# A change to a kernel

A Trainium2 kernel in Tile. Each change is traced through the code before it is run; then its result is given, and at the end why.

## The inputs

From the reference program:

~~~python
D_MODEL = 1024
BATCH = 1
SEQ = 256
DEPTH = 2
CHUNK = 64
MEM_LEN = 256
HEAD_GROUP = 64
A_WIDTH = 384
B_WIDTH = 320
C_WIDTH = 320
MIX_WIDTH = A_WIDTH + B_WIDTH + C_WIDTH
N_MIX_GROUPS = MIX_WIDTH // HEAD_GROUP
C_GROUPS = C_WIDTH // HEAD_GROUP
A_KERNEL = 31
B_KERNEL = 3
GMLP_BLOCK = 128
PROJ_WIDTH = 2 * A_WIDTH + 3 * B_WIDTH + 2 * C_WIDTH
X_HEADS = 4
X_HEAD_DIM = D_MODEL // X_HEADS
D_FF = 2816
N_EXPERTS = 8
TOP_K = 2
D_EXPERT = 3584
N_DENSE = (DEPTH + 1) // 2
N_MOE = DEPTH // 2
EPS = 1e-6
HEAD_DIM = 64
N_HEADS_A = 8
N_HEADS_B = 8
N_KV_HEADS_B = 2
DILATED_BRANCHES = ((128, 1), (512, 4), (2048, 16))
WINDOW_B = 128
REL_BUCKETS = 32
REL_MAX_DIST = 1024
N_REL_HEADS = N_HEADS_A + N_HEADS_B
D_ATTN_IN = (3 * N_HEADS_A + N_HEADS_B + 2 * N_KV_HEADS_B) * HEAD_DIM
D_ATTN_OUT = (N_HEADS_A + N_HEADS_B) * HEAD_DIM
RWKV_HEAD = 64
RWKV_HEADS = D_MODEL // RWKV_HEAD
DECAY_LORA = 64
AAA_LORA = 64
GATE_LORA = 128
D_FF_2 = 4 * D_MODEL
NORM_EPS = 1e-6
def setup_inputs(seed=0):
    out = dict(first_inputs(seed))
    for name, value in second_inputs(seed + 1).items():
        if name != "x":
            out[name + "_2"] = value
    return out
def setup_inputs(seed=0):
    import zlib
    import numpy as np
    out = dict(_drawn_inputs(seed))
    spreads = {}
    factors = {'ln_c_g': 3.19,
     'ln_c_b': 2.718,
     'norm_x_g': 7.948,
     'norm_mem_g': 3.091,
     'attn_sink_2': 8.0,
     'rk_gn_b_2': 5.81,
     'rk_w1_2': 2.864,
     'rk_w2_2': 3.247}
    for name, (base, spread) in spreads.items():
        noise = np.random.default_rng([zlib.crc32(name.encode()), seed]).standard_normal(out[name].shape)
        drawn = base * np.exp(spread * noise) if base else spread * noise
        out[name] = __import__('jax').numpy.asarray(drawn.astype(out[name].dtype))
    for name, factor in factors.items():
        out[name] = (out[name] * factor).astype(out[name].dtype)
    return out
~~~

## The kernel

This version passes the check below. Parts that the changes do not touch are left out, as marked.

~~~python
import math
from contextlib import ExitStack, contextmanager
import numpy as np
import concourse.bass as bass
import concourse.tile as tile
from concourse import mybir
F32 = mybir.dt.float32
F32R = mybir.dt.float32r
I32 = mybir.dt.int32
U32 = mybir.dt.uint32
BF16 = mybir.dt.bfloat16
AF = mybir.ActivationFunctionType
OP = mybir.AluOpType
AX = mybir.AxisListType
PSUM = bass.MemoryType.PSUM
P = 128
D = 1024
KD = 8
S = 256
FF = 2816
E = 8
FE = 3584
NEG = -1e30
# ... lines 24 to 65 left out
class Pack:
    def __init__(self):
        self.at, self.parts, self.n = {}, [], 0
    def add(self, name, a):
        a = np.asarray(a, np.float32).reshape(P, -1)
        self.at[name] = (self.n, self.n + a.shape[1])
        self.parts.append(a)
        self.n += a.shape[1]
    def array(self):
        return np.ascontiguousarray(np.concatenate(self.parts, 1))
def constants():
    c = Pack()
    i = np.arange(P)
    c.add("ident", np.eye(P))
    c.add("ones", np.ones((P, P)))
    c.add("before", (i[:, None] < i[None, :]).astype(np.float32))
    c.add("iota", np.broadcast_to(i[None, :], (P, P)))
    g = np.arange(16)
# ... lines 84 to 89 stand in the diff
    n = ((np.abs(d) <= 64) & ok).astype(int) + ((d % 4 == 0) & ok) + ((d % 16 == 0) & ok)
    bias = np.concatenate([np.tile(np.where(n > 0, np.log(np.maximum(n, 1)), NEG), (8, 1)),
                           np.tile(np.where(np.abs(d) <= 128, 0.0, NEG), (8, 1))])
    j = np.arange(64)
    for d in range(2):
        same = i[:, None] // 64 == i[None, :] // 64
        first = (i[:, None] < i[None, :]) if d == 0 else (i[:, None] > i[None, :])
        c0 = math.exp(-0.5)
# ... lines 98 to 103 stand in the diff
def prepare(inp):
    a = {}
    a["x"] = inp["x"].reshape(S, D)
    a["mem"] = inp["mem"].reshape(S, D)
# ... lines 108 to 110 left out
    for L in range(2):
# ... lines 112 to 115 left out
        a[f"xk{L}"] = tiles_by_columns(inp["w_xkv"][L][:, :D])
        a[f"xv{L}"] = np.ascontiguousarray(inp["w_xkv"][L][:, D:])
# ... lines 118 to 142 left out
    a["rk_l1"] = tiles_by_columns(np.concatenate(
        [cat2(inp[f"rk_{n}1_2"][0]) for n in "wag"], 1))
# ... lines 145 to 166 left out
    a["final_g"] = inp["norm_final_g"].reshape(1, D)
    return a, c.at, f.at
ROWS = {"ffn_g": (0, 1024), "ln_c_g": (1024, 1344), "ln_c_b": (1344, 1664), "gmlp_b": (1664, 2304)}
class K:
    def __init__(self, tc, d, cat, fat, ctx):
# ... lines 172 to 174 left out
        pool = lambda name, bufs=1, **kw: ctx.enter_context(tc.tile_pool(name=name, bufs=bufs, **kw))
        self.const = pool("const")
        self.hp = pool("hp")
        self.sm = pool("sm", 3)
        self.dram = pool("dram", 1, space=bass.MemoryType.DRAM)
        self.ps = pool("ps", 1, space=PSUM)
        self.feats = self.const.tile([P, d["feats"].shape[1]], F32, name="feats")
        self.cons = self.const.tile([P, d["consts"].shape[1]], F32, name="cons")
# ... lines 183 to 190 stand in the diff
            yield
    def load_consts(self):
        self.nc.sync.dma_start(self.cons, self.d["consts"])
        self.nc.sync.dma_start(self.feats, self.d["feats"])
    def c(self, name):
        i, j = self.cat[name]
        return self.cons[:, i:j]
    def f(self, name):
        i, j = self.fat[name]
        return self.feats[:, i:j]
    def bank(self, tag="mm", bufs=2, dt=F32):
        return self.ps.tile([P, 512], dt, name="ps_" + tag, tag=tag, bufs=bufs)
    def rsqrt(self, x, n, scale, eps, op=OP.add):
        nc = self.nc
        v, y, q, m = (self.sm.tile([P, n], F32, name="rs_" + a) for a in "vyqm")
        nc.vector.tensor_scalar(v, x, scale, eps, op0=OP.mult, op1=op)
        nc.vector.tensor_scalar(y.bitcast(I32), v.bitcast(I32), -0.5, float(0x5F3759DF),
                                op0=OP.mult, op1=OP.add)
        nc.vector.tensor_scalar(m, v, -0.5, None, op0=OP.mult)
        for _ in range(3):
            if n <= 2:
                for i in range(n):
                    c = slice(i, i + 1)
                    nc.vector.tensor_scalar(q[:, c], y[:, c], y[:, c], m[:, c], op0=OP.mult, op1=OP.mult)
                for i in range(n):
                    c = slice(i, i + 1)
                    nc.vector.tensor_scalar(y[:, c], q[:, c], 1.5, y[:, c], op0=OP.add, op1=OP.mult)
            else:
                nc.vector.tensor_mul(q, y, y)
                nc.vector.tensor_mul(q, q, m)
                nc.vector.scalar_tensor_tensor(y, q, 1.5, y, op0=OP.add, op1=OP.mult)
        return y
    def row_tile(self, name, ap, n, pool=None, tag=None):
        t = (pool or self.row).tile([P, n], F32, name=name, tag=tag or "row")
        self.nc.sync.dma_start(t, bass.AP(tensor=ap.tensor, offset=ap.offset, ap=[[0, P], [1, n]]))
# ... lines 226 to 229 left out
    def weights(self, ap, shape, gain=None):
        nc = self.nc
        m = math.prod(shape[1:])
        st = self.wst.tile([P, 2048], F32, name="wst")
# ... lines 234 to 239 left out
        per = 1024 // m
# ... lines 241 to 264 left out
    def rows(self, name, k0, n, gain=None):
# ... lines 266 to 271 left out
    def product(self, out, terms, start=True, stop=True):
        n = len(terms) * 3
        i = 0
        for lh, ll, rh, rl in terms:
            for a, b in ((lh, rh), (ll, rh), (lh, rl)):
                self.nc.tensor.matmul(out, a, b, start=start and i == 0, stop=stop and i == n - 1,
                                      skip_group_check=True)
# ... lines 279 to 299 left out
        for k0 in range(0, KD, 2):
# ... lines 301 to 311 left out
        for k0, b in self.turned(h, r):
# ... lines 313 to 318 left out
    def proj_T(self, w, xT, t0, n, evac):
        hi, lo = xT
        for i in range(t0, t0 + n, 2):
            c = min(2, t0 + n - i)
            ws = self.cols(w, i, c)
            b = self.bank().rearrange("p (c s) -> p c s", c=2)
            for j in range(c):
                wh, wl = ws[j]
                self.product(b[:, j], [(wh[:, k], wl[:, k], hi[:, k], lo[:, k])
                                       for k in range(wh.shape[1])])
            evac(i, b[:, :c])
    def accs(self):
        return [[self.bank("acc", 4) for _ in range(2)] for _ in range(2)]
    def down(self, acc, xh, xl, w, k0, n, first, last, gain=None):
# ... lines 333 to 341 left out
    def proj(self, w, xT, gain=None):
        hi, lo = xT
        acc = self.accs()
        for k in range(0, KD, 2):
            self.down(acc, lambda j: hi[:, k + j], lambda j: lo[:, k + j], w, k, 2, k == 0, k == KD - 2,
                      None if gain is None else [gain[:, k + j:k + j + 1] for j in range(2)])
        return acc
# ... lines 349 to 353 left out
    def by_group(self, r):
# ... lines 355 to 358 left out
        rT = self.sm.tile([16, S], F32, name="rT", bufs=2)
        nc.scalar.copy(rT, pt[0:16, :S])
        gT = self.c("groups_T").rearrange("p (k c) -> p k c", k=8)
        for k0 in range(0, 8, 2):
# ... lines 363 to 367 left out
    def mixer(self, h, L, filler):
        nc = self.nc
        ctx = ExitStack()
        with ctx:
            mp = ctx.enter_context(self.tc.tile_pool(name=f"mix{L}", bufs=1, reuse_waits="tile"))
# ... lines 373 to 444 left out
            mu = self.sm.tile([P, 2], F32, name="mu")
# ... lines 446 to 520 left out
        kT = pool.tile([P, KD, S], F32, name="kT", tag="kT", bufs=1)
        v = pool.tile([P, 2, D], F32, name="v", tag="v", bufs=1)
        self.proj_T(f"xk{L}", xT, 0, 8, lambda i, b: nc.scalar.copy(kT[:, i:i + 2], b))
        acc = self.proj(f"xv{L}", xT)
# ... lines 525 to 528 left out
    def cross(self, h, kv, L):
        nc = self.nc
        kT, v = kv
        with ExitStack() as ctx:
            mp = ctx.enter_context(self.tc.tile_pool(name=f"cross{L}", bufs=1, reuse_waits="tile"))
# ... lines 534 to 565 left out
        sm = self.sm.tile([P, n], F32, name="smm")
        nc.vector.reduce_max(mx, s, axis=AX.X)
# ... lines 568 to 574 left out
    def ffn(self, h):
        nc = self.nc
        with ExitStack() as ctx:
            mp = ctx.enter_context(self.tc.tile_pool(name="ffn", bufs=2, reuse_waits="tile"))
# ... lines 579 to 591 left out
    def moe(self, h):
        nc = self.nc
        with ExitStack() as ctx:
            mp = ctx.enter_context(self.tc.tile_pool(name="moe", bufs=1, reuse_waits="tile"))
            xn = mp.tile([P, 2, D], F32, name="xn", tag="oh")
# ... lines 597 to 624 left out
            ev = mp.tile([P, 2], F32, name="ev")
# ... lines 626 to 633 left out
            at = mp.tile([P, 2, E], F32, name="at")
            cb = mp.tile([P, 2, E], F32, name="cb")
# ... lines 636 to 718 left out
    def moe_block(self, mp, e, i, x, acc):
# ... lines 720 to 733 left out
        bt = self.bank("tr")
# ... lines 735 to 739 left out
        for k0 in (0, 2):
# ... lines 741 to 749 left out
    def add_normed(self, up, h, acc, g, tag="u"):
# ... lines 751 to 765 left out
    def bias_table(self, pool):
# ... lines 767 to 770 left out
        row = pool.tile([16, 511], F32, name="relrow", tag="as", bufs=3)
        one = pool.tile([32, 511], F32, name="relone", tag="apT", bufs=2)
# ... lines 773 to 776 left out
        scr = self.dram.tile([16, 511], F32, name="relscr")
        nc.sync.dma_start(scr, row)
        m = pool.tile([P, 16, 384], F32, name="biasm")
        nc.sync.dma_start(m, bass.AP(tensor=scr.tensor, offset=scr.offset, ap=[[1, P], [511, 16], [1, 384]]))
        return m
    def attention(self, h):
        nc = self.nc
        with ExitStack() as ctx:
            mp = ctx.enter_context(self.tc.tile_pool(name="att", bufs=1, reuse_waits="tile"))
# ... lines 786 to 790 left out
            kT = mp.tile([P, 5, S], F32, name="akT")
# ... lines 792 to 814 left out
            oT = (self.xp.tile([P, KD, S], F32R, name="ao_h", tag="xT_h"),
                  self.xp.tile([P, KD, S], F32R, name="ao_l", tag="xT_l"))
            for q in range(8):
                if q % 2 == 0:
                    bo = self.bank("acc", 4).rearrange("p (c s) -> p c s", c=2)
                for half in range(2):
# ... lines 821 to 832 left out
                    sm = self.sm.tile([P, 2], F32, name="asm")
# ... lines 834 to 849 left out
                    bt = self.bank("tr")
# ... lines 851 to 863 left out
    def mlp(self, h, L):
        nc = self.nc
        with ExitStack() as ctx:
            mp = ctx.enter_context(self.tc.tile_pool(name=f"mlp{L}", bufs=2, reuse_waits="tile"))
            xT = self.norm_T(h, self.f(f"norm2_{L}2"))
            acc = self.accs()
            for i in range(0, 32, 2):
# ... lines 871 to 874 left out
                self.proj_T(f"mlp1{L}", xT, i, 2, lambda _, b: nc.scalar.activation(r, b, AF.Relu))
                nc.gpsimd.tensor_mul(q, r, r)
                self.split(ah, al, q)
                self.down(acc, lambda j: ah[:, j], lambda j: al[:, j], f"mlp2{L}", i, 2, i == 0, i == 30)
            self.add_normed(mp, h, acc, self.norm2(L, 3))
# ... lines 880 to 899 stand in the diff
                    b = self.bank("tr")
                    for f in range(2):
                        for c in range(4):
                            cs = slice(f * S + c * 64, f * S + c * 64 + 64)
                            for par in range(2):
                                src = slice(64 - 64 * par, 128 - 64 * par)
                                nc.tensor.matmul(b[64 * par:64 * par + 64, cs], y[src, f0 + f, c],
                                                 self.ident[src, src], start=True, stop=True,
# ... lines 908 to 916 stand in the diff
            gn = self.f("norm2_10")
# ... lines 918 to 962 stand in the diff
                    for cc in range(2):
                        src = slice(cc * 64, cc * 64 + 64)
# ... lines 965 to 1003 stand in the diff
        nc.sync.dma_start(a2, self.d["rk_a2"])
        sg = mp.tile([P, 2, D], F32, name="rsg")
        for t in range(2):
            for hf in range(2):
                cl = slice(hf * 512, (hf + 1) * 512)
# ... lines 1009 to 1017 stand in the diff
            nc.tensor.matmul(b[:, :S], a2[d * 64:d * 64 + 64, f * P:(f + 1) * P], aT[d * 64:d * 64 + 64],
# ... lines 1019 to 1029 stand in the diff
                nc.tensor.matmul(b[:, t * S:(t + 1) * S], sg[:, t, f * P:(f + 1) * P], dec,
                                 start=True, stop=True, skip_group_check=True)
            b4 = b.rearrange("p (t x s) -> p t x s", t=2, x=2)
            e1, e2, e3 = (mp.tile([P, S], F32, name=n, bufs=2) for n in ("e1", "e2", "e3"))
            nc.scalar.activation(e1.rearrange("p (t s) -> p t s", t=2), b4[:, :, 0], AF.Exp)
            nc.scalar.activation(e2.rearrange("p (t s) -> p t s", t=2), b4[:, :, 1], AF.Exp)
            nc.scalar.activation(e3.rearrange("p (t s) -> p t s", t=2), b4[:, :, 1], AF.Exp, scale=-1.0)
# ... lines 1037 to 1083 stand in the diff
        x = lp.tile([P, 32, 32], F32, name="lx")
        tmp = lp.tile([P, 1024], F32, name="lt")
# ... lines 1086 to 1091 stand in the diff
            nc.vector.transpose(n[ps].rearrange("p t s -> p (t s)"),
                                nt[ps, :, t0:t0 + 32].rearrange("p q t -> p t q"))
        for s in (range(31) if d == 0 else range(31, 0, -1)):
            ts = slice(s + 1, 32) if d == 0 else slice(0, s)
            js = slice(0, s + 1) if d == 0 else slice(s, 32)
            nt_, nj = ts.stop - ts.start, js.stop - js.start
            tv = tmp[:, :nt_ * nj].rearrange("p (t j) -> p t j", t=nt_)
# ... lines 1099 to 1217 stand in the diff
        nc = tc.nc
        k.load_consts()
        h = k.hp.tile([P, 2, D], F32, name="h")
        nc.sync.dma_start(h, d["x"].rearrange("(t p) c -> p t c", p=P))
        want = lambda *n: stage is None or stage == "all" or stage in n
        with k.dense("a"):
            if want("mix0", "x0", "f0", "mix1", "x1", "moe", "b1", "l0"):
                block1(k, h, want)
            if want("b1", "all"):
                g = k.row_tile("final", d["final_g"], D)
# ... lines 1228 to 1238 left out
def block1(k, h, want):
    tc, nc, d = k.tc, k.nc, k.d
    with ExitStack() as ctx:
        if want("x0", "x1", "b1", "l0"):
            kp = ctx.enter_context(tc.tile_pool(name="kv", bufs=1, reuse_waits="tile"))
# ... lines 1244 to 1279 left out
~~~

## The check

Each version is built for the chip and then run in the instruction-level simulator with its race detector on. The run must end, and the outputs must be finite and agree with the reference within bounds. A version can fail by a data race, a semaphore race, a deadlock, NaN or inf, wrong values, a read of memory that it has not written, or a refusal by the build. The simulator fills memory that was never written with NaN and refuses most reads of bytes that still belong to an earlier tile. Tile gives a tile its slot at its first write; tiles of one tag take their slots in the order in which the code first writes them, while other ready work may be reordered; a deadlock over slots is found when the kernel is built. The race detector takes semaphore waits and drains, with what follows from them, as order. Queue order serves between TensorE's matmuls and transposes, except in the row-tile case below; on another engine it does not order a compute instruction's write after an earlier compute instruction's read, whatever the distance. It also counts as data races, when nothing orders them, two engines on one PSUM bank and 32-partition quadrant, reads included; two matmuls from different row tiles of one tiling mode into one bank and quadrant; and two Pool instructions in which different Q7 cores both read or both write the same 16 partitions, the cores being counted from each operand's start partition. A wait on an engine's compute instruction covers its earlier compute instructions. Most reads of SBUF or PSUM bytes last written under another tensor's name are refused, padding included.

## Change 1, to the kernel above

~~~diff
--- before.py
+++ after.py
@@ -84,6 +84,10 @@
     ind = np.stack([(g[None, :] == 2 * k + i[:, None] // 64) for k in range(8)], 1)
     c.add("groups", ind.astype(np.float32))
     c.add("groups_T", pad_tile(ind.transpose(2, 1, 0).reshape(16, -1).T.astype(np.float32), P).T)
+    ev = np.zeros((P, 16))
+    for par in range(2):
+        ev[np.arange(8) * 2 + par, par * 8 + np.arange(8)] = 1
+    c.add("even", ev)
     d = np.arange(512) - 255
     buckets = (bucket(d)[None, :] == np.arange(32)[:, None]).astype(np.float32)
     ok = np.abs(d) <= 255
@@ -98,6 +102,7 @@
         c.add(f"decay{d}", np.stack([same & ~first, same & ~first & (i[:, None] != i[None, :])], 1) * c0)
         f = (i[:, None] % 64 < j[None, :]) if d == 0 else (i[:, None] % 64 > j[None, :])
         c.add(f"strict{d}", f.astype(np.float32))
+        c.add(f"nstrict{d}", -f.astype(np.float32))
         c.add(f"upto{d}", (f | (i[:, None] % 64 == j[None, :])).astype(np.float32))
     return c, np.concatenate([buckets, bias.astype(np.float32)])[:, 510::-1]
 HEAD_COLS = np.arange(D).reshape(8, 2, 64).transpose(1, 0, 2).reshape(-1)
@@ -183,8 +188,8 @@
         self.ident = self.c("ident")
         self.uid = 0
     @contextmanager
-    def dense(self, name, st=4, wb=5):
-        pool = self.tc.tile_pool
+    def dense(self, name, st=4, wb=5, side=None):
+        pool = lambda **kw: self.tc.tile_pool(side=side, **kw)
         with pool(name="wst" + name, bufs=st, reuse_waits="tile") as self.wst, pool(name="whp" + name, bufs=wb, reuse_waits="tile") as self.whp, \
                 pool(name="wlp" + name, bufs=wb, reuse_waits="tile") as self.wlp, pool(name="xp" + name, bufs=2, reuse_waits="tile") as self.xp, \
                 pool(name="row" + name, bufs=2, reuse_waits="tile") as self.row, pool(name="wk" + name, bufs=1, reuse_waits="tile") as self.wk:
@@ -880,20 +885,38 @@
     def rwkv(self, h):
         nc, tc = self.nc, self.tc
         with ExitStack() as ctx:
-            rp = ctx.enter_context(tc.tile_pool(name="rw", bufs=1, reuse_waits="tile"))
-            rT, kT, kk = (rp.tile([P, KD, S], F32, name=n) for n in ("rT", "rkT", "kk"))
-            vx = rp.tile([P, KD, 4, 64], F32, name="vx")
-            tT = rp.tile([65, 2, S], F32, name="tT")
-            aT = rp.tile([P, S], F32, name="aT")
-            gT = rp.tile([P, 2, S], F32, name="gT")
-            nc.gpsimd.memset(tT[64:65], 1.0)
-            with self.dense("c", 3, 4):
-                self.rwkv_inputs(h, rT, kT, kk, vx, tT, aT, gT)
-            yp = ctx.enter_context(tc.tile_pool(name="ry", bufs=1, reuse_waits="tile"))
-            y = yp.tile([P, KD, 4, 64], F32, name="ry")
-            for d in range(2):
-                self.rwkv_dir(d, rT, kT, kk, vx, tT, aT, gT, y)
-            with self.dense("d"):
+            pool = lambda ctx, name, side, bufs=1: ctx.enter_context(
+                tc.tile_pool(name=name, bufs=bufs, side=side, reuse_waits="tile"))
+            lp = pool(ctx, "rwl", "left")
+            vx = lp.tile([P, KD, 4, 64], F32, name="vx")
+            gT = lp.tile([P, 2, S], F32, name="gT")
+            y = lp.tile([P, KD, 4, 64], F32, name="ry")
+            scr = self.dram.tile([2, 4, P, KD, 448], F32, name="rwscr")
+            with ExitStack() as left:
+                with ExitStack() as right:
+                    rz = pool(right, "rwz", "right")
+                    rT, z0, z1, rk = (rz.tile([P, KD, S], F32, name=n) for n in ("rT", "z0", "z1", "rk"))
+                    tT = rz.tile([65, 2, S], F32, name="tT")
+                    aT = rz.tile([P, S], F32, name="aT")
+                    nc.gpsimd.memset(tT[64:65], 1.0)
+                    with self.dense("c", 3, 4, "right"):
+                        self.rwkv_inputs(h, rT, z0, z1, rk, vx, tT, aT, gT)
+                    cp = pool(left, "rwc", "left")
+                    nt, xt, pc, bon = ([cp.tile(sh, F32, name=f"{n}{d}") for d in range(2)] for n, sh in (
+                        ("nt", [P, KD * 4, 64]), ("xt", [P, KD * 4, 64]), ("pc", [P, KD, 4]), ("bon", [P, KD, 4])))
+                    ip = pool(left, "rwi", "left")
+                    bp = pool(right, "rwb", "right")
+                    for d in range(2):
+                        self.rwkv_blocks(bp, d, rT, z0, z1, rk, tT, aT, nt[d], pc[d], bon[d], scr)
+                        self.rwkv_inverse(ip, d, nt[d], xt[d])
+                with ExitStack() as right:
+                    kp = pool(right, "rwk", "right")
+                    gw = [self.rwkv_gates(kp, d, vx, gT, bon[d], y) for d in range(2)]
+                    st = [None, None]
+                    for i in range(4):
+                        for d in range(2):
+                            st[d] = self.rwkv_chunk(kp, d, i, st[d], scr, xt[d], pc[d], vx, gw[d], y)
+            with self.dense("d", side="right"):
                 yT = (self.xp.tile([P, KD, S], F32R, name="ry_h", tag="xT_h"),
                       self.xp.tile([P, KD, S], F32R, name="ry_l", tag="xT_l"))
                 for f0 in range(0, KD, 2):
@@ -908,9 +931,10 @@
                                                  skip_group_check=True)
                     self.split(yT[0][:, f0:f0 + 2], yT[1][:, f0:f0 + 2], b.rearrange("p (f s) -> p f s", f=2))
                 self.add_normed(self.wk, h, self.proj("rk_o", yT), self.norm2(1, 1))
-    def rwkv_inputs(self, h, rT, kT, kk, vx, tT, aT, gT):
-        nc = self.nc
-        with self.tc.tile_pool(name="rin", bufs=1, reuse_waits="tile") as mp:
+    def rwkv_inputs(self, h, rT, z0, z1, rk, vx, tT, aT, gT):
+        nc = self.nc
+        lo_, hi_ = slice(0, 64), slice(64, 128)
+        with self.tc.tile_pool(name="rin", bufs=1, side="right", reuse_waits="tile") as mp:
             hT = mp.tile([P, KD, S + 2], F32, name="hT")
             nc.gpsimd.memset(hT[:, :, 0:1], 0.0)
             nc.gpsimd.memset(hT[:, :, S + 1:S + 2], 0.0)
@@ -918,45 +942,64 @@
             for k0, b in self.turned(h, self.rms(h)):
                 for k in range(k0, k0 + 2):
                     nc.scalar.activation(hT[:, k, 1:S + 1], b[:, k - k0], AF.Copy, scale=gn[:, k:k + 1])
-            dp = mp.tile([P, KD, S], F32, name="dp")
-            dn = mp.tile([P, KD, S], F32, name="dn")
-            mid = hT[:, :, 1:S + 1]
-            for k0 in (0, 4):
-                ks = slice(k0, k0 + 4)
-                nc.vector.tensor_sub(dp[:, ks], hT[:, ks, 0:S], mid[:, ks])
-                nc.gpsimd.tensor_sub(dn[:, ks], hT[:, ks, 2:S + 2], mid[:, ks])
             mup = self.f("mu_prev").rearrange("p (c k) -> p c k", c=6)
             mun = self.f("mu_next").rearrange("p (c k) -> p c k", c=6)
-            def mixed(c, eng):
+            mu0 = self.sm.tile([P, 6 * KD], F32, name="mu0", bufs=1)
+            nc.vector.tensor_add(mu0, self.f("mu_prev"), self.f("mu_next"))
+            nc.vector.tensor_scalar(mu0, mu0, -1.0, 1.0, op0=OP.mult, op1=OP.add)
+            mu0 = mu0.rearrange("p (c k) -> p c k", c=6)
+            def mixed(c):
                 hi = self.xp.tile([P, KD, S], F32R, name="mx_h", tag="xT_h")
                 lo = self.xp.tile([P, KD, S], F32R, name="mx_l", tag="xT_l")
                 for k0 in range(0, KD, 4):
                     m = mp.tile([P, 4, S], F32, name="mixt", bufs=2)
+                    n = mp.tile([P, 4, S], F32, name="mixn", bufs=2)
                     for k in range(4):
                         q = k0 + k
-                        eng.scalar_tensor_tensor(m[:, k], dp[:, q], mup[:, c, q:q + 1], mid[:, q],
-                                                 op0=OP.mult, op1=OP.add)
-                        eng.scalar_tensor_tensor(m[:, k], dn[:, q], mun[:, c, q:q + 1], m[:, k],
-                                                 op0=OP.mult, op1=OP.add)
+                        nc.scalar.activation(m[:, k], hT[:, q, 1:S + 1], AF.Copy, scale=mu0[:, c, q:q + 1])
+                        nc.gpsimd.tensor_scalar(n[:, k], hT[:, q, 2:S + 2], mun[:, c, q:q + 1], None, op0=OP.mult)
+                    nc.gpsimd.tensor_add(m, m, n)
+                    for k in range(4):
+                        q = k0 + k
+                        nc.vector.scalar_tensor_tensor(m[:, k], hT[:, q, 0:S], mup[:, c, q:q + 1], m[:, k],
+                                                       op0=OP.mult, op1=OP.add)
                     self.split(hi[:, k0:k0 + 4], lo[:, k0:k0 + 4], m)
                 return hi, lo
-            self.proj_T("rk_k", mixed(2, nc.vector), 0, 8, lambda i, b: nc.scalar.copy(kT[:, i:i + 2], b))
-            self.proj_T("rk_r", mixed(0, nc.vector), 0, 8, lambda i, b: nc.scalar.copy(rT[:, i:i + 2], b))
+            kk = mp.tile([P, KD, S], F32, name="kk")
             kg = self.f("k_k")
             grp = self.c("groups").rearrange("p (k g) -> p k g", k=8)
             pg = self.bank("tr")
-            for k in range(KD):
-                sq = mp.tile([P, S], F32, name="ksq", bufs=2)
-                nc.vector.tensor_scalar(kk[:, k], kT[:, k], kg[:, k:k + 1], None, op0=OP.mult)
-                nc.scalar.activation(sq, kk[:, k], AF.Square)
-                for t in range(2):
-                    nc.tensor.matmul(pg[:, t * 16:(t + 1) * 16], sq[:, t * P:(t + 1) * P], grp[:, k],
-                                     start=k + t == 0, stop=k == KD - 1, skip_group_check=True)
+            def ev_k(i, b):
+                nc.scalar.copy(z1[lo_, i:i + 2], b[lo_])
+                nc.scalar.copy(z0[hi_, i:i + 2], b[hi_])
+                for k in (i, i + 1):
+                    sq = mp.tile([P, S], F32, name="ksq", bufs=2)
+                    nc.vector.tensor_scalar(kk[:, k], b[:, k - i], kg[:, k:k + 1], None, op0=OP.mult)
+                    nc.scalar.activation(sq, kk[:, k], AF.Square)
+                    for t in range(2):
+                        nc.tensor.matmul(pg[:, t * 16:(t + 1) * 16], sq[:, t * P:(t + 1) * P], grp[:, k],
+                                         start=k + t == 0, stop=k == KD - 1, skip_group_check=True)
+            self.proj_T("rk_k", mixed(2), 0, 8, ev_k)
             r = self.rsqrt(pg[:, 0:32], 32, 1.0, 1e-30, op=OP.max)
             nc.vector.tensor_scalar(r, r, 1e12, None, op0=OP.min)
             for k0, pb in self.by_group(r):
-                nc.vector.tensor_mul(kk[:, k0:k0 + 2], kk[:, k0:k0 + 2], pb)
-            acc = self.proj("rk_v", mixed(3, nc.vector))
+                ks = slice(k0, k0 + 2)
+                nc.vector.tensor_mul(z0[lo_, ks], kk[lo_, ks], pb[lo_])
+                nc.vector.tensor_mul(z1[hi_, ks], kk[hi_, ks], pb[hi_])
+            rg = self.f("r_k")
+            def ev_r(i, b):
+                nc.scalar.copy(rT[:, i:i + 2], b)
+                for k in (i, i + 1):
+                    for ps, z in ((lo_, z1), (hi_, z0)):
+                        nc.vector.scalar_tensor_tensor(rk[ps, k], b[ps, k - i], rg[ps, k:k + 1], z[ps, k],
+                                                       op0=OP.mult, op1=OP.mult)
+            self.proj_T("rk_r", mixed(0), 0, 8, ev_r)
+            def ev_w(i, b):
+                for d in range(2):
+                    nc.scalar.activation(tT[0:64, d], b[64 * d:64 * d + 64, 0], AF.Tanh)
+            self.proj_T("rk_l1", mixed(1), 0, 1, ev_w)
+            self.proj_T("rk_l1", mixed(4), 1, 1, lambda i, b: nc.scalar.copy(aT, b[:, 0]))
+            acc = self.proj("rk_v", mixed(3))
             for t in range(2):
                 for hf in range(2):
                     a4 = acc[t][hf].rearrange("p (f q v) -> p f q v", f=4, q=2)
@@ -965,39 +1008,11 @@
                         f4 = slice(hf * 4, hf * 4 + 4)
                         nc.scalar.copy(vx[64:128, f4, 2 * t + cc], a4[src, :, 0])
                         nc.vector.tensor_copy(vx[0:64, f4, 2 * t + cc], a4[src, :, 1])
-            def ev_w(i, b):
-                for d in range(2):
-                    nc.scalar.activation(tT[0:64, d], b[64 * d:64 * d + 64, 0], AF.Tanh)
-            self.proj_T("rk_l1", mixed(1, nc.vector), 0, 1, ev_w)
-            self.proj_T("rk_l1", mixed(4, nc.vector), 1, 1, lambda i, b: nc.scalar.copy(aT, b[:, 0]))
-            self.proj_T("rk_l1", mixed(5, nc.vector), 2, 2,
+            self.proj_T("rk_l1", mixed(5), 2, 2,
                         lambda i, b: nc.scalar.activation(gT, b, AF.Sigmoid))
-    def rwkv_dir(self, d, rT, kT, kk, vx, tT, aT, gT, y):
-        nc, tc = self.nc, self.tc
-        with ExitStack() as ctx:
-            cp = ctx.enter_context(tc.tile_pool(name=f"core{d}", bufs=1, reuse_waits="tile"))
-            m1 = cp.tile([P, KD, 4, 2, P], F32, name="m1")
-            m3 = cp.tile([P, KD, 4, 2, P], F32, name="m3")
-            nt = cp.tile([P, KD * 4, 64], F32, name="nt")
-            pc = cp.tile([P, KD, 4], F32, name="pc")
-            bon = cp.tile([P, KD, 4], F32, name="bon")
-            nc.gpsimd.memset(m1[64:128, :, :, 0, 64:128], 0.0)
-            nc.gpsimd.memset(m1[0:64, :, :, 1, 0:64], 0.0)
-            with ExitStack() as c2:
-                self.rwkv_blocks(c2.enter_context(tc.tile_pool(name=f"blk{d}", bufs=1, reuse_waits="tile")),
-                                 d, rT, kT, kk, tT, aT, m1, m3, nt, pc, bon)
-            with ExitStack() as c2:
-                xp = c2.enter_context(tc.tile_pool(name=f"inv{d}", bufs=1, reuse_waits="tile"))
-                xt = xp.tile([P, KD * 4, P], F32, name="xt")
-                nc.gpsimd.memset(xt, 0.0)
-                with tc.tile_pool(name=f"lane{d}", bufs=1, reuse_waits="tile") as lp:
-                    self.rwkv_inverse(lp, d, nt, xt)
-                oo = cp.tile([P, KD, 4, 64], F32, name="oo")
-                self.rwkv_chain(xp, d, m1, m3, xt, pc, vx, oo)
-            with tc.tile_pool(name=f"out{d}", bufs=1, reuse_waits="tile") as op:
-                self.rwkv_out(op, d, oo, vx, bon, gT, y)
-    def rwkv_blocks(self, mp, d, rT, kT, kk, tT, aT, m1, m3, nt, pc, bon):
-        nc = self.nc
+    def rwkv_blocks(self, mp, d, rT, z0, z1, rk, tT, aT, nt, pc, bon, scr):
+        nc = self.nc
+        lo_, hi_ = slice(0, 64), slice(64, 128)
         w2 = mp.tile([65, D], F32, name="w2")
         nc.sync.dma_start(w2, self.d["rk_w2"][d])
         a2 = mp.tile([P, D], F32, name="a2")
@@ -1009,9 +1024,15 @@
                 b = self.bank()
                 nc.tensor.matmul(b, tT[:, d, t * P:(t + 1) * P], w2[:, cl], start=True, stop=True)
                 nc.scalar.activation(sg[:, t, cl], b, AF.Sigmoid)
-        a0, ka, rk = self.f("a0")[:, d * 8:d * 8 + 8], self.f("k_a"), self.f("r_k")
+        a0, ka = self.f("a0")[:, d * 8:d * 8 + 8], self.f("k_a")
         k1 = self.sm.tile([P, KD], F32, name="k1")
         nc.vector.tensor_scalar(k1, ka, -1.0, 1.0, op0=OP.mult, op1=OP.add)
+        f0, f1, g0, g1 = (self.sm.tile([P, KD], F32, name=n) for n in ("zf0", "zf1", "zg0", "zg1"))
+        for ps, (fa, ga), (fk, gk) in ((lo_, (f0, g0), (f1, g1)), (hi_, (f1, g1), (f0, g0))):
+            nc.vector.memset(fa[ps], 1.0)
+            nc.vector.memset(ga[ps], 0.0)
+            nc.vector.tensor_copy(fk[ps], ka[ps])
+            nc.vector.tensor_copy(gk[ps], k1[ps])
         a = mp.tile([P, KD, S], F32, name="ra")
         for f in range(KD):
             b = self.bank()
@@ -1019,11 +1040,10 @@
                              start=True, stop=True)
             nc.scalar.activation(a[:, f], b[:, :S], AF.Sigmoid, bias=a0[:, f:f + 1])
         dec = self.c(f"decay{d}")
-        strict, upto = self.c(f"strict{d}"), self.c(f"upto{d}")
-        grp = self.c("groups")[:, 0:2]
-        pbon = self.bank("acc", 4)
-        ch = lambda t, ps: t.rearrange("p (c s) -> p c s", c=4)[ps]
-        lo_, hi_ = slice(0, 64), slice(64, 128)
+        strict, nstrict, upto = self.c(f"strict{d}"), self.c(f"nstrict{d}"), self.c(f"upto{d}")
+        grp = self.c("groups").rearrange("p (k g) -> p k g", k=8)
+        pbon = self.bank("tr")
+        ch = lambda t: t.rearrange("p (c s) -> p c s", c=4)
         for f in range(KD):
             b = self.bank()
             for t in range(2):
@@ -1037,47 +1057,49 @@
             i0 = 0 if d == 0 else 63
             b5 = b.rearrange("p (t x c s) -> p t x c s", t=2, x=2, c=2)
             nc.scalar.activation(pc[:, f].rearrange("p (t c) -> p t c", t=2), b5[:, :, 0, :, i0], AF.Exp, scale=-1.0)
-            bb, kd, q = (mp.tile([P, S], F32, name=n, bufs=2) for n in ("bb", "kd", "q"))
-            nc.gpsimd.tensor_mul(bb, kk[:, f], a[:, f])
-            nc.gpsimd.tensor_scalar(kd, a[:, f], ka[:, f:f + 1], k1[:, f:f + 1], op0=OP.mult, op1=OP.add)
-            nc.gpsimd.tensor_mul(kd, kd, kT[:, f])
-            nc.gpsimd.tensor_scalar(q, rT[:, f], rk[:, f:f + 1], None, op0=OP.mult)
-            nc.gpsimd.tensor_mul(q, q, kd)
+            mt = mp.tile([P, 4, 448], F32, name="mt", bufs=2)
+            bk = mp.tile([P, 4, 2, 64], F32, name="bk", bufs=2)
+            aw, t0 = ([mp.tile([P, S], F32, name=f"{n}{x}", bufs=2) for x in range(2)] for n in ("aw", "zt"))
+            for x, (z, fx, gx) in enumerate(((z0, f0, g0), (z1, f1, g1))):
+                nc.scalar.activation(aw[x], a[:, f], AF.Identity, scale=fx[:, f:f + 1], bias=gx[:, f:f + 1])
+                nc.gpsimd.tensor_mul(t0[x], z[:, f], e3)
+                nc.vector.tensor_mul(bk[:, :, x], ch(aw[x]), ch(t0[x]))
+            q = mp.tile([P, S], F32, name="q", bufs=2)
+            nc.scalar.activation(q, a[:, f], AF.Identity, scale=ka[:, f:f + 1], bias=k1[:, f:f + 1])
+            nc.gpsimd.tensor_mul(q, q, rk[:, f])
+            nc.tensor.matmul(pbon[0:16, :S], grp[:, f], q, start=f == 0, stop=f == KD - 1, skip_group_check=True)
+            nc.vector.tensor_mul(mt[lo_, :, 0:64], ch(z0[lo_, f]), ch(e1[lo_]))
+            nc.vector.tensor_mul(mt[hi_, :, 64:128], ch(z1[hi_, f]), ch(e1[hi_]))
+            nc.gpsimd.tensor_mul(mt[:, :, 128:192], ch(rT[:, f]), ch(e2))
+            bt = self.bank("tr").rearrange("p (x c s) -> p x c s", x=2, c=4)
+            for par, ps, other in ((0, lo_, hi_), (1, hi_, lo_)):
+                g = self.bank("acc", 4).rearrange("p (c s) -> p c s", c=4)
+                for c in range(4):
+                    bkc = bk[ps, c].rearrange("p x s -> p (x s)")
+                    step = 128 - 64 * par
+                    m = mt[ps, c, 64 * par:64 * par + 64]
+                    m = bass.AP(tensor=m.tensor, offset=m.offset, ap=[list(m.ap[0]), [step, 2], [1, 64]])
+                    nc.tensor.matmul(g[:, c].rearrange("p (x s) -> p x s", x=2), bkc, m,
+                                     start=True, stop=True, skip_group_check=True)
+                    nc.tensor.transpose(bt[:, par, c], bkc, self.ident[ps, ps])
+                wc, oc = slice(64 * par, 64 * par + 64), slice(256 + 128 * par, 320 + 128 * par)
+                nc.vector.tensor_mul(nt[ps, f * 4:f * 4 + 4], g[ps, :, 0:64],
+                                     nstrict[ps, None, :].to_broadcast([64, 4, 64]))
+                nc.vector.tensor_mul(mt[other, :, wc], g[other, :, 0:64],
+                                     strict[other, None, :].to_broadcast([64, 4, 64]))
+                nc.vector.tensor_mul(mt[:, :, oc], g[:, :, 64:128], upto[:, None, :].to_broadcast([P, 4, 64]))
+            m = mt[:, :, 192:448].rearrange("p c (x y s) -> p x c y s", x=2, y=2)
+            nc.scalar.copy(m[:, :, :, 0], bt)
+            nc.sync.dma_start(scr[d, :, :, f].rearrange("c p x -> p c x"), mt)
+        bs = self.sm.tile([16, S], F32, name="bs", bufs=1)
+        nc.scalar.copy(bs, pbon[0:16, :S])
+        b = self.bank()
+        for par in range(2):
             for c in range(4):
-                for par in range(2):
-                    nc.tensor.matmul(pbon[64 - 64 * par:128 - 64 * par, f * 4 + c:f * 4 + c + 1],
-                                     q[:, c * 64:(c + 1) * 64], grp[:, par:par + 1],
-                                     start=True, stop=True, skip_group_check=True)
-            bk = mp.tile([P, 4, 2, 64], F32, name="bk", bufs=2)
-            for par, ps in ((0, lo_), (1, hi_)):
-                ac = slice(0, 64) if par == 0 else slice(64, 128)
-                rc = slice(64, 128) if par == 0 else slice(0, 64)
-                nc.vector.scalar_tensor_tensor(m1[ps, f, :, par, ac], ch(kk[:, f], ps), -1.0, ch(e1, ps),
-                                               op0=OP.mult, op1=OP.mult)
-                nc.vector.tensor_mul(m1[ps, f, :, par, rc], ch(rT[:, f], ps), ch(e2, ps))
-                nc.vector.tensor_mul(bk[ps, :, par], ch(bb, ps), ch(e3, ps))
-                nc.vector.tensor_mul(bk[ps, :, 1 - par], ch(kd, ps), ch(e3, ps))
-            bt = self.bank("tr")
-            for par, ps in ((0, lo_), (1, hi_)):
-                g = self.bank("acc", 4)
-                for c in range(4):
-                    nc.tensor.matmul(g[:, c * P:(c + 1) * P], bk[ps, c].rearrange("p x s -> p (x s)"),
-                                     m1[ps, f, c, par], start=True, stop=True, skip_group_check=True)
-                    nc.tensor.transpose(bt[:, (par * 4 + c) * 64:(par * 4 + c + 1) * 64],
-                                        bk[ps, c].rearrange("p x s -> p (x s)"), self.ident[ps, ps])
-                g = g.rearrange("p (c x) -> p c x", c=4)
-                ac = slice(0, 64) if par == 0 else slice(64, 128)
-                oc = slice(64, 128) if par == 0 else slice(0, 64)
-                other = hi_ if par == 0 else lo_
-                nc.vector.tensor_mul(nt[ps, f * 4:f * 4 + 4], g[ps, :, ac],
-                                     strict[ps, None, :].to_broadcast([64, 4, 64]))
-                nc.vector.tensor_mul(m1[other, f, :, par, ac], g[other, :, ac],
-                                     strict[other, None, :].to_broadcast([64, 4, 64]))
-                nc.vector.tensor_mul(m3[:, f, :, par, oc], g[:, :, oc],
-                                     upto[:, None, :].to_broadcast([P, 4, 64]))
-                nc.scalar.copy(m3[:, f, :, par, ac],
-                               bt[:, par * 256:par * 256 + 256].rearrange("p (c s) -> p c s", c=4))
-        nc.vector.tensor_copy(bon, pbon[:, :32].rearrange("p (f c) -> p f c", f=KD))
+                nc.tensor.matmul(b[64 - 64 * par:128 - 64 * par, c * KD:(c + 1) * KD],
+                                 bs[:, c * 64:(c + 1) * 64], self.c("even")[0:16, par * KD:(par + 1) * KD],
+                                 start=True, stop=True, skip_group_check=True)
+        nc.vector.tensor_copy(bon.rearrange("p f c -> p c f"), b[:, :32].rearrange("p (c f) -> p c f", c=4))
     def rwkv_inverse(self, lp, d, nt, xt):
         nc = self.nc
         n = lp.tile([P, 32, 32], F32, name="ln")
@@ -1086,6 +1108,10 @@
         nc.gpsimd.memset(x, 0.0)
         xf = x.rearrange("p t j -> p (t j)")
         nc.gpsimd.memset(bass.AP(tensor=xf.tensor, offset=xf.offset, ap=[list(xf.ap[0]), [33, 32]]), 1.0)
+        a, b = (0, 1) if d == 0 else (1, 0)
+        pr = lambda par, w: slice(64 * par + 32 * w, 64 * par + 32 * w + 32)
+        for par in range(2):
+            nc.gpsimd.memset(xt[pr(par, b), :, 32 * a:32 * a + 32], 0.0)
         for i in range(4):
             ps = slice(32 * i, 32 * i + 32)
             t0 = 32 * (i % 2)
@@ -1099,119 +1125,132 @@
             nc.vector.tensor_mul(tv, n[:, ts, s:s + 1].to_broadcast([P, nt_, nj]),
                                  x[:, s:s + 1, js].to_broadcast([P, nt_, nj]))
             nc.vector.tensor_add(x[:, ts, js], x[:, ts, js], tv)
-        a, b = (0, 1) if d == 0 else (1, 0)
+        xd = lp.tile([P, 32, 32], F32, name="lxd")
         xn = lp.tile([P, 32, 32], F32, name="lxn", tag="lt")
+        nc.vector.transpose(xd.rearrange("p q t -> p t q"), x.rearrange("p t j -> p (t j)"))
+        nc.vector.transpose(xn.rearrange("p q j -> p j q"), x.rearrange("p t j -> p j t"))
         for i in range(4):
             ps = slice(32 * i, 32 * i + 32)
-            nc.vector.transpose(xt[ps, :, 32 * i:32 * i + 32].rearrange("p q t -> p t q"),
-                                x[ps].rearrange("p t j -> p (t j)"))
-            if i % 2 == a:
-                nc.vector.transpose(xn[ps].rearrange("p q j -> p j q"),
-                                    x[ps].rearrange("p t j -> p j t"))
+            nc.scalar.copy(xt[ps, :, 32 * (i % 2):32 * (i % 2) + 32], xd[ps])
         zs = lp.tile([P, 32, 32], F32, name="lz", tag="ln")
+        cb = slice(32 * b, 32 * b + 32)
         for q0 in (0, 16):
             z = self.bank()
             for par in range(2):
-                pa, pb = (slice(64 * par + 32 * w, 64 * par + 32 * w + 32) for w in (a, b))
+                pa, pb = pr(par, a), pr(par, b)
                 for q in range(16):
-                    nc.tensor.matmul(z[pb, q * 32:(q + 1) * 32], nt[pa, q0 + q, 32 * b:32 * b + 32],
+                    nc.tensor.matmul(z[pb, q * 32:(q + 1) * 32], nt[pa, q0 + q, cb],
                                      xn[pa, q0 + q], start=True, stop=True, skip_group_check=True)
                 nc.scalar.copy(zs[pb, q0:q0 + 16], z[pb].rearrange("p (q j) -> p q j", q=16))
             z = self.bank()
             for par in range(2):
-                pa, pb = (slice(64 * par + 32 * w, 64 * par + 32 * w + 32) for w in (a, b))
-                cb = slice(64 * par + 32 * b, 64 * par + 32 * b + 32)
+                pa, pb = pr(par, a), pr(par, b)
                 for q in range(16):
-                    nc.tensor.matmul(z[pa, q * 32:(q + 1) * 32], zs[pb, q0 + q], xt[pb, q0 + q, cb],
+                    nc.tensor.matmul(z[pa, q * 32:(q + 1) * 32], zs[pb, q0 + q], xd[pb, q0 + q],
                                      start=True, stop=True, skip_group_check=True)
                 nc.scalar.copy(xt[pa, q0:q0 + 16, cb], z[pa].rearrange("p (q j) -> p q j", q=16))
-    def rwkv_chain(self, xp, d, m1, m3, xt, pc, vx, oo):
-        nc = self.nc
-        lo_, hi_ = slice(0, 64), slice(64, 128)
-        sides = ((0, lo_, hi_), (1, hi_, lo_))
-        order = range(4) if d == 0 else range(3, -1, -1)
-        rs = None
-        for i, c in enumerate(order):
-            if rs is None:
-                rs = xp.tile([P, KD, 2, 64], F32, name="rs", bufs=2)
-                for par, own, other in sides:
-                    nc.gpsimd.memset(rs[own, :, par], 0.0)
-            ru = xp.tile([P, KD, 2, 64], F32, name="ru", bufs=2)
-            for par, own, other in sides:
-                nc.gpsimd.tensor_copy(rs[other, :, par], vx[other, :, c])
-                nc.gpsimd.tensor_copy(ru[other, :, par], vx[other, :, c])
-            w = xp.tile([P, KD, 64], F32, name="rw", bufs=2)
-            o1 = xp.tile([P, KD, 64], F32, name="ro1", bufs=2)
-            for f0 in (0, 4):
-                fs = slice(f0, f0 + 4)
-                p1 = self.bank("acc", 4).rearrange("p (f q v) -> p f q v", f=4, q=2)
-                for f in range(4):
-                    for par in range(2):
-                        nc.tensor.matmul(p1[:, f, par], m1[:, f0 + f, c, par], rs[:, f0 + f, par],
-                                         start=True, stop=True, skip_group_check=True)
-                for par, own, other in sides:
-                    nc.scalar.copy(w[own, fs], p1[own, :, par])
-                    nc.vector.tensor_copy(o1[other, fs], p1[other, :, par])
-            p2 = self.bank().rearrange("p (f v) -> p f v", f=KD)
-            for f in range(KD):
-                nc.tensor.matmul(p2[:, f], xt[:, f * 4 + c], w[:, f], start=True, stop=True, skip_group_check=True)
-            for par, own, other in sides:
-                nc.scalar.copy(ru[own, :, par], p2[own])
-            rn = xp.tile([P, KD, 2, 64], F32, name="rs", bufs=2) if i < 3 else None
-            for f0 in (0, 4):
-                fs = slice(f0, f0 + 4)
-                p3 = self.bank("acc", 4).rearrange("p (f q v) -> p f q v", f=4, q=2)
-                for f in range(4):
-                    for par in range(2):
-                        nc.tensor.matmul(p3[:, f, par], m3[:, f0 + f, c, par], ru[:, f0 + f, par],
-                                         start=True, stop=True, skip_group_check=True)
-                for par, own, other in sides:
-                    if rn is not None:
-                        cn = order[i + 1]
-                        t = xp.tile([P, 4, 64], F32, name="rt", bufs=2)
-                        nc.vector.tensor_add(t[own], rs[own, fs, par], p3[own, :, par])
-                        nc.vector.tensor_mul(rn[own, fs, par], t[own],
-                                             pc[own, fs, cn:cn + 1].to_broadcast([64, 4, 64]))
-                    nc.vector.tensor_add(oo[other, fs, c], o1[other, fs], p3[other, :, par])
-            rs = rn
-    def rwkv_out(self, xp, d, oo, vx, bon, gT, y):
-        nc = self.nc
-        g2 = xp.tile([P, D], F32, name="g2")
+    def rwkv_gates(self, kp, d, vx, gT, bon, y):
+        nc = self.nc
+        g2 = kp.tile([P, D], F32, name="g2")
         nc.sync.dma_start(g2, self.d["rk_g2"][d])
         gn = []
         for i in range(2):
-            t = xp.tile([P, 512], F32, name=f"gn{i}")
+            t = kp.tile([P, 512], F32, name=f"gn{i}")
             for q in range(2):
                 ap = self.d["rk_gn"][i:i + 1, q]
                 nc.sync.dma_start(t[64 * q:64 * q + 64],
                                   bass.AP(tensor=ap.tensor, offset=ap.offset, ap=[[0, 64], [1, 512]]))
-            gn.append(t.rearrange("p (f v) -> p f v", f=KD)[:, :, None].to_broadcast([P, KD, 4, 64]))
-        mu = self.sm.tile([P, 32], F32, name="gmu")
-        b32 = lambda t: t.rearrange("p (f c) -> p f c", f=KD)[:, :, :, None].to_broadcast([P, KD, 4, 64])
-        sq = xp.tile([P, KD, 4, 64], F32, name="gsq")
-        nc.vector.reduce_sum(mu.rearrange("p (f c) -> p f c", f=KD), oo, axis=AX.X)
-        nc.vector.tensor_scalar(mu, mu, 1.0 / 64, None, op0=OP.mult)
-        nc.vector.tensor_sub(oo, oo, b32(mu))
-        nc.scalar.activation(sq, oo, AF.Square)
-        va = self.sm.tile([P, 32], F32, name="gva")
-        nc.vector.reduce_sum(va.rearrange("p (f c) -> p f c", f=KD), sq, axis=AX.X)
-        r = self.rsqrt(va, 32, 1.0 / 64, 64e-5)
-        nc.vector.tensor_mul(oo, oo, b32(r))
-        nc.vector.tensor_mul(oo, oo, gn[0])
-        nc.vector.tensor_add(oo, oo, gn[1])
-        nc.gpsimd.tensor_mul(sq, vx, bon[:, :, :, None].to_broadcast([P, KD, 4, 64]))
-        nc.vector.tensor_add(oo, oo, sq)
+            gn.append(t.rearrange("p (f v) -> p f v", f=KD))
+        gw = kp.tile([P, KD, 4, 64], F32, name=f"gw{d}")
         for c in range(4):
+            vb = kp.tile([P, KD, 64], F32, name="vb", bufs=2)
+            nc.gpsimd.tensor_mul(vb, vx[:, :, c], bon[:, :, c:c + 1].to_broadcast([P, KD, 64]))
+            nc.gpsimd.tensor_add(vb, vb, gn[1])
             b = self.bank()
             for par in range(2):
                 nc.tensor.matmul(b[64 - 64 * par:128 - 64 * par], gT[:, d, c * 64:(c + 1) * 64],
                                  g2[:, par * 512:par * 512 + 512], start=True, stop=True, skip_group_check=True)
             b = b.rearrange("p (f v) -> p f v", f=KD)
+            nc.vector.tensor_mul(gw[:, :, c], gn[0], b)
             if d == 0:
-                nc.vector.tensor_mul(y[:, :, c], oo[:, :, c], b)
+                nc.vector.tensor_mul(y[:, :, c], vb, b)
             else:
-                nc.vector.tensor_mul(oo[:, :, c], oo[:, :, c], b)
-                nc.vector.tensor_add(y[:, :, c], y[:, :, c], oo[:, :, c])
+                nc.vector.tensor_mul(vb, vb, b)
+                nc.gpsimd.tensor_add(y[:, :, c], y[:, :, c], vb)
+        return gw
+    def rwkv_chunk(self, kp, d, i, prev, scr, xt, pc, vx, gw, y):
+        nc = self.nc
+        lo_, hi_ = slice(0, 64), slice(64, 128)
+        sides = ((0, lo_, hi_), (1, hi_, lo_))
+        order = range(4) if d == 0 else range(3, -1, -1)
+        c = order[i]
+        mc = kp.tile([P, KD, 448], F32, name="mc", bufs=3)
+        nc.sync.dma_start(mc, scr[d, c])
+        rs = kp.tile([P, KD, 2, 64], F32, name=f"rs{d}")
+        ru = kp.tile([P, KD, 2, 64], F32, name=f"ru{d}")
+        st = kp.tile([P, KD, 64], F32, name=f"st{d}", bufs=2)
+        if prev is None:
+            nc.gpsimd.memset(st, 0.0)
+            for par, own, other in sides:
+                nc.gpsimd.memset(rs[own, :, par], 0.0)
+        else:
+            t = prev
+            pcb = pc[:, :, c:c + 1].to_broadcast([P, KD, 64])
+            for par, own, other in sides:
+                nc.vector.tensor_mul(rs[own, :, par], t[own], pcb[own])
+            if i < 3:
+                nc.gpsimd.tensor_mul(st, t, pcb)
+        for par, own, other in sides:
+            nc.scalar.copy(rs[other, :, par], vx[other, :, c])
+            nc.scalar.copy(ru[other, :, par], vx[other, :, c])
+        pw = self.bank("acc", 4).rearrange("p (f v) -> p f v", f=KD)
+        for f in range(KD):
+            for par, own, other in sides:
+                nc.tensor.matmul(pw[own, f], mc[:, f, 64 * par:64 * par + 64], rs[:, f, par],
+                                 start=True, stop=True, skip_group_check=True)
+        w = kp.tile([P, KD, 64], F32, name=f"rw{d}")
+        nc.scalar.activation(w, pw, AF.Copy, scale=-1.0)
+        po = self.bank("tr").rearrange("p (f v) -> p f v", f=KD)
+        pu = self.bank("acc", 4).rearrange("p (f v) -> p f v", f=KD)
+        for f in range(KD):
+            for par, own, other in sides:
+                nc.tensor.matmul(pu[own, f], xt[own, f * 4 + c], w[own, f], start=True, stop=True,
+                                 skip_group_check=True)
+        for f in range(KD):
+            for par, own, other in sides:
+                nc.tensor.matmul(po[other, f], mc[own, f, 128:192], rs[own, f, par], start=True, stop=False,
+                                 skip_group_check=True)
+        for par, own, other in sides:
+            nc.scalar.copy(ru[own, :, par], pu[own])
+        nxt = None
+        if i < 3:
+            ps = self.bank("acc", 4).rearrange("p (f v) -> p f v", f=KD)
+            for f in range(KD):
+                for par, own, other in sides:
+                    s0 = 192 + 128 * par
+                    nc.tensor.matmul(ps[own, f], mc[:, f, s0:s0 + 64], ru[:, f, par], start=True, stop=True,
+                                     skip_group_check=True)
+            nxt = kp.tile([P, KD, 64], F32, name=f"sn{d}")
+            nc.vector.tensor_add(nxt, st, ps)
+        for f in range(KD):
+            for par, own, other in sides:
+                s0 = 256 + 128 * par
+                nc.tensor.matmul(po[other, f], mc[:, f, s0:s0 + 64], ru[:, f, par], start=False, stop=True,
+                                 skip_group_check=True)
+        b8 = lambda t: t[:, :, None].to_broadcast([P, KD, 64])
+        mu, va = (self.sm.tile([P, KD], F32, name=n) for n in ("gmu", "gva"))
+        o, sq = (kp.tile([P, KD, 64], F32, name=n, bufs=2) for n in ("ro", "rq"))
+        nc.vector.reduce_sum(mu, po, axis=AX.X)
+        nc.vector.tensor_scalar(mu, mu, 1.0 / 64, None, op0=OP.mult)
+        nc.vector.tensor_sub(o, po, b8(mu))
+        nc.scalar.activation(sq, o, AF.Square)
+        nc.vector.reduce_sum(va, sq, axis=AX.X)
+        r = self.rsqrt(va, KD, 1.0 / 64, 64e-5)
+        nc.vector.tensor_mul(o, o, b8(r))
+        eng = nc.gpsimd if i < 3 else nc.vector
+        eng.tensor_mul(o, o, gw[:, :, c])
+        eng.tensor_add(y[:, :, c], y[:, :, c], o)
+        return nxt
 def body(tc, d, cat, fat, stage=None):
     with ExitStack() as ctx:
         k = K(tc, d, cat, fat, ctx)
~~~

### Trace

1. The hunks in order:
   - Constants: "even" (16 columns) and "nstrict{d}" (64 columns each).
   - `dense` gains `side`.
   - `rwkv`: left and right pools, DRAM tile `scr` [2, 4, P, 8, 448], chunks interleaved over both directions.
   - `rwkv_inputs`: `z0`, `z1`, `rk` replace `kT` and the outer `kk`; mixing by ScalarE, Pool and VectorE; `pg` is written inside `ev_k`.
   - `rwkv_blocks`: `mt` [P, 4, 448], `bk`, `pbon` moved to tag "tr", one `bt` for both parities, DMA to `scr`, bonus through `bs` and "even".
   - `rwkv_inverse`: `xd`, `xt` narrowed to 64 columns.
   - `rwkv_gates` and `rwkv_chunk` replace the chain and output functions; banks `pw`, `pu`, `ps`, `po`.

2. Constants. "even" puts 1 at row 2j+par, column par*8+j. `self.c("even")[0:16, par*KD:(par+1)*KD]` is [16, 8], and group row 2f+par goes to column f. The output `b[64-64*par:128-64*par, c*KD:(c+1)*KD]` matches the swapped halves that `vx` uses. "nstrict" carries the minus sign that `m1` used to carry. The meaning closes.

3. Pools. Left: `vx` 8 KiB, `gT` 2 KiB, `ry` 8 KiB, then `nt` and `xt` 32 KiB and the inverse tiles. Right: four 8 KiB tiles, `tT` 2 KiB, `aT` 1 KiB, then the block pool near 58 KiB. The sizes of `feats` and of some work tiles are left out, so the full total cannot be formed. Each side opens and closes its pools in stack order: `rwc` and `rwi` go left while `rwz` is still open on the right. Nothing printed refuses this.

4. `rwkv_inputs`. Does every half of `z0` and `z1` have a writer? `ev_k` copies `b[lo_]` into `z1[lo_]` and `b[hi_]` into `z0[hi_]`; the by_group loop writes `z0[lo_]` and `z1[hi_]` with the normalised `kk`. All four halves are filled before `rwkv_blocks`. `ev_r` takes the raw key from `z1[lo_]` and `z0[hi_]`, which is correct. Pool touches only `hT`, `m` and `n` in SBUF. `mixed` computes mu0*mid + mun*next + mup*prev with mu0 = 1-mup-mun, equal to the old form.

5. `pg`. Its first matmul has `start=k + t == 0`, that is, only at k=0, t=0; the other columns find their bits clear and overwrite once, then add. One start per bank, with K=128 throughout, is sound. `pbon[0:16, :S]` starts only at f=0 and addresses one region, also sound.

6. Tag "tr" has two banks. `pbon` holds one for all eight f, so `bt` rotates through the other. Can that deadlock? `bt` of f is released by `nc.scalar.copy(m[:, :, :, 0], bt)`, which needs nothing from f+1. The old code held `pbon` in "acc" over sixteen `g` tiles with four slots, which needs slots taken from those free rather than in strict rotation. It closes.

7. `mt` coverage. Columns 0:64: low half from `z0`, high half from `g` of par 0. Columns 64:128: high half from `z1`, low half from par 1. Columns 128:192 come from `rT`. Columns 256:320 and 384:448 come from `upto`, 192:256 and 320:384 from the copy of `bt`. All 448 are written before the DMA. For par 0 the moving operand takes 0:64 and 128:192 (step 128); for par 1, 64:128 and 128:192 (step 64). The indices are right.

8. The transposes. For each f, one `bt` is taken before the parity loop:
   `nc.tensor.transpose(bt[:, par, c], bkc, self.ident[ps, ps])`.
   With par=0, `bkc` is on partitions 0-63, row tile 0; with par=1, on 64-127, row tile 64. Both have K=64 and 128 output partitions, so they share one tiling mode. `bt` is 2*4*64 = 512 fp32, one bank, and every transpose covers all four quadrants. Does a wait separate the parities? In the removed code `nc.scalar.copy(m3[:, f, :, par, ac], bt[...])` stood inside the parity loop, so par 1's first transpose into that bank had to wait for a ScalarE read, which itself waited for par 0's transposes. The new copy comes once, after both parities.

9. Can another wait stand in for it? At f=0 the sequence is g0 matmul c=3, transpose par 0 c=3, g1 matmul c=0, transpose par 1 c=0. g1 takes another "acc" bank, whose wait can only concern old readers. Its operands `bk[hi_]` and `mt[hi_, c, 64:192]` were written before the loop. VectorE's par 0 writes to `mt` go to columns 0:64 and 256:320, which it does not read. Even if a coarse overlap forced a wait on them, they wait on the g0 matmul c=3, which precedes transpose par 0 c=3 and so does not cover it. Only queue order is left. The Trainium skill's PSUM page states that different row tiles may not access one PSUM bank at the same time, that software must synchronise them, and that such writes raise the collision error. This pair is unordered on the first f.

10. `rwkv_inverse`. Par 0 and par 1 read different row tiles but write `z[pb]` in different quadrants, and the second product writes `z[pa]`, again one quadrant per parity. `xt` is filled by the diagonal copies, the memset and the last copy. It closes.

11. `rwkv_chunk`, rows. `pu[own, f]` from `own` and `po[other, f]` from `own` give each quadrant one row tile. The later `po` products have K=128, another mode. No collision of step 8's kind.

12. `rwkv_chunk`, bits. For f=0..7, `po[other, f]` is written with `start=True, stop=False`, all in one bank; afterwards the same columns are written with `start=False`. By the PSUM page, each `first_mm` clears the bits of the whole 2 KiB bank on the quadrants written. After f=7 only columns 448:512 have bits set. The second product at f=0 to 6 therefore overwrites the `mc[own, f, 128:192]` term, and only f=7 adds. On chunk 0 `rs[own]` is zero, so nothing is lost there; from i=1 the state's contribution is lost for seven of eight f. These are finite wrong values.

13. `rwkv_gates` uses K=128 products, with VectorE taking one PSUM input per instruction. `gw` and `y` are filled at d=0 before d=1 adds. The `scr` write and reload of `mc` go through one named DRAM tile, whose dependencies are tracked.

14. Ranking. Step 8's pair is met first, in `rwkv_blocks` at d=0, f=0, and no wait in the printed code orders it. Step 12's loss is met later and shows only in the final comparison. The forecast is a data race over the `bt` bank between transposes of the two row tiles.

Verdict before the run: it fails with a data race (chance of passing: 3 in 100).

### Result

The version failed with a data race.

~~~text
PsumBankConflict: PSUM bank conflict (core 0): PE WRITE(ps_tr_28066) and the earlier PE WRITE(ps_tr_28066) both use PSUM bank 0, partitions 0-31, and nothing orders them: the earlier instruction is PE instruction #10869 and engine PE is only synchronized with PE instructions through #10857. PSUM collision: two Tensor Engine matmuls from different row tiles (stationary operands at SBUF partitions 0 and 64, tiling mode 64x128) write the same PSUM bank quadrant (partitions 0-127 and 0-127) without ordering. The PE array runs different row tiles of one tiling mode concurrently; on trn2 this is NRT error 1004 (PSUM_COLLISION) at 4 or more fp32 columns per matmul and silently wrong sums at 1-2 columns.
Prior Instruction I-28075 :  PE Matmult out=[dt.float32@ps_tr_28066_set+192:[[512, 128], [1, 64]]] in=[dt.float32@cons_70_set:[[2576, 64], [1, 64]], dt.float32@bk_28048_set+384:[[512, 64], [1, 128]]] start_tensor_calc=True stop_tensor_calc=True is_transpose=True tile_size=(64, 128) tile_position=(0, 0) 
Current Instruction I-28081 :  PE Matmult out=[dt.float32@ps_tr_28066_set+256:[[512, 128], [1, 64]]] in=[dt.float32@cons_70_set+164928:[[2576, 64], [1, 64]], dt.float32@bk_28048_set+32768:[[512, 64], [1, 128]]] start_tensor_calc=True stop_tensor_calc=True is_transpose=True tile_size=(64, 128) tile_position=(64, 0) 
~~~

## Trying a fix

Steps 8 and 9 found it: #10869 is `I-28081`, the parity 1 transpose at row 64, writing `ps_tr_28066` after `I-28075` at row 0, with PE synchronised only through #10857. Step 12's cleared `po` bits are a second fault, mended too.

~~~diff
--- before.py
+++ after.py
@@ -1089,6 +1089,5 @@
                                      strict[other, None, :].to_broadcast([64, 4, 64]))
                 nc.vector.tensor_mul(mt[:, :, oc], g[:, :, 64:128], upto[:, None, :].to_broadcast([P, 4, 64]))
-            m = mt[:, :, 192:448].rearrange("p c (x y s) -> p x c y s", x=2, y=2)
-            nc.scalar.copy(m[:, :, :, 0], bt)
+                nc.scalar.copy(mt[:, :, 192 + 128 * par:256 + 128 * par], bt[:, par])
             nc.sync.dma_start(scr[d, :, :, f].rearrange("c p x -> p c x"), mt)
         bs = self.sm.tile([16, S], F32, name="bs", bufs=1)
@@ -1219,5 +1218,5 @@
         for f in range(KD):
             for par, own, other in sides:
-                nc.tensor.matmul(po[other, f], mc[own, f, 128:192], rs[own, f, par], start=True, stop=False,
+                nc.tensor.matmul(po[other, f], mc[own, f, 128:192], rs[own, f, par], start=f == 0, stop=False,
                                  skip_group_check=True)
         for par, own, other in sides:
~~~

The parity 0 copy reads the `bt` bank before parity 1 writes it, so the bank dependency makes the row 64 transposes wait for ScalarE, which waited for the row 0 ones, as in the removed code. The two copies still fill columns 192:256 and 320:384. With `start=f == 0` each half of `po` is cleared once, so all eight later products add. No space is added. The chunk code has not run yet, so a further fault could be hidden there. Chance of passing: 77 in 100.

The patched version passed the check.

The run confirms that reading `bt[:, par]` inside the parity loop orders the two row tiles; the patched version was not run on a chip. It cures the fault, giving up the single copy: parity 1's transposes now wait for parity 0's copy. The `po` hunk was not tested alone. "#10869 is `I-28081`" is false: the message gives #10869 to the earlier instruction, `I-28075`.

## Why change 1 failed

The deciding rule, stated in the message and on the Trainium skill's PSUM page, is that different row tiles of one tiling mode may not write one bank and quadrant at once; queue order does not cover it. Before the change, `nc.scalar.copy(m3[:, f, :, par, ac], ...)` held the parities apart. A chip could be harmed if the two overlap in time: the page measured error 1004 at 4 or more columns, and these transposes have 64.

The trace in hindsight. Steps 8 and 9 decided it; the message confirms the pair, the 64x128 mode and the missing wait. That the pair lies at d=0, f=0 is likely, since the message prints no loop trip. Small false words:
- Step 1 lists "one `bt` for both parities" as altered. The old code also took one per f; only the copy moved.
- Step 4: "Pool touches only `hT`, `m` and `n`". It also reads the `mun` scalar from `feats`; harmless.
- Step 13: "`gw` and `y` are filled at d=0". Direction 1's `gw` is filled at d=1.
- Step 2: "nstrict" carries the minus sign of `m1` only into `nt`. The sign on the path to `w` is now `scale=-1.0` in `rwkv_chunk`.

Step 12's second fault is real by the PSUM page, but no run showed it alone; the patched version removes it with `start=f == 0`. The patched version also settles steps 3 and 6 for the build. Step 3 rested on left-out sizes, step 6 on a guess about slot choice.

To carry over. When an evacuation copy is moved out of a loop over partition halves, check whether its read was the only wait between TensorE writes from different row tiles of one tiling mode into one PSUM bank and quadrant.
